# A change to a kernel

A Trainium2 kernel in raw Bass. Each change is traced through the code before it is run; then its result is given, and at the end why.

## The inputs

From the reference program:

~~~python
D_MODEL = 1024
BATCH = 1
SEQ = 512
DEPTH = 2
N_EVEN = (DEPTH + 1) // 2
N_ODD = DEPTH // 2
NSA_HEADS = 8
HEAD_DIM = 64
KV_GROUPS = 2
HEADS_PER_GROUP = NSA_HEADS // KV_GROUPS
N_BRANCH = 3
CMP_BLOCK = 32
CMP_STRIDE = 16
CMP_HIDDEN = 128
SEL_BLOCK = 64
SEL_TOPK = 8
WINDOW = 512
Q_BLOCK = 128
FORCE_BONUS = 1e4
NEG = -1e30
POOL_WIDTH = D_MODEL // 2
POOL_WINDOWS = (2, 4, 8, 16)
POOL_GROUPS = len(POOL_WINDOWS)
POOL_GROUP_DIM = POOL_WIDTH // POOL_GROUPS
NSA_WIDTH = NSA_HEADS * HEAD_DIM
KV_WIDTH = KV_GROUPS * HEAD_DIM
GATE_WIDTH = NSA_HEADS * N_BRANCH
IN_WIDTH = NSA_WIDTH + N_BRANCH * 2 * KV_WIDTH + GATE_WIDTH + POOL_WIDTH
MIX_WIDTH = NSA_WIDTH + POOL_WIDTH
CONV_WIDTH = 31
FFN_HIDDEN = -(-8 * D_MODEL // (3 * 256)) * 256
DEPTH_2 = 1
GLA_HEADS = 4
GLA_DK = 64
GLA_DV = 128
GLA_QK_DIM = GLA_HEADS * GLA_DK
GLA_V_DIM = GLA_HEADS * GLA_DV
GATE_RANK = 16
GATE_NORMALIZER = 16.0
CHUNK = 64
CONV_DIM = 512
CONV_WIDTH_2 = 3
IN_DIM = sum(IN_SPLITS)
def setup_inputs(seed=0):
    out = dict(first_inputs(seed))
    for name, value in second_inputs(seed + 1).items():
        if name != "x":
            out[name + "_2"] = value
    return out
def setup_inputs(seed=0):
    import zlib
    import numpy as np
    out = dict(_drawn_inputs(seed))
    spreads = {}
    factors = {'cmp_pos_k': 8.0,
     'conv_b_pw1': 3.768,
     'conv_ln_b': 4.489,
     'conv_b_pw2': 2.701,
     'b_gate_2': 3.8,
     'gn_g_2': 3.755,
     'ln3_g_2': 27.76}
    for name, (base, spread) in spreads.items():
        noise = np.random.default_rng([zlib.crc32(name.encode()), seed]).standard_normal(out[name].shape)
        drawn = base * np.exp(spread * noise) if base else spread * noise
        out[name] = __import__('jax').numpy.asarray(drawn.astype(out[name].dtype))
    for name, factor in factors.items():
        out[name] = (out[name] * factor).astype(out[name].dtype)
    return out
~~~

## The kernel

This version passes the check below. Parts that the changes do not touch are left out, as marked.

~~~python
from contextlib import ExitStack
import concourse.bass as bass
from concourse import mybir
F32 = mybir.dt.float32
F32R = mybir.dt.float32r
ALU = mybir.AluOpType
ACT = mybir.ActivationFunctionType
AXX = mybir.AxisListType.X
P = 128
S = 512
TB = S // P
D = 1024
KD = D // P
SLOT = 2048
NH, GR, HPG, DH = 8, 2, 4, 64
NCMP = 31
NCP = 32
FH = 2816
KF = FH // P
KHALF = KF // 2
IN1 = 1816
CONV = 31
CPAD = CONV - 1
PETAPS = 12
PPAD = 16
CH = 64
NCH = S // CH
GH, GDK, GDV = 4, 64, 128
LEVELS = (32, 16, 8, 4, 2, 1)
PHASES = [
# ... lines 31 to 36 left out
N0, T0, F0 = {}, {}, {}
_n = _t = _f = 0
for _name, _c, _per in PHASES:
    N0[_name], T0[_name], F0[_name] = _n, _t, _f
    _n, _t = _n + _c, _t + int(_c * _per)
    _f += _c if _per == 2 else 0
NPANEL, NTILE = _n, _t
PARAMS = [("mix_norm", 16), ("ffn_norm", 16), ("final_norm", 8), ("ln1_g_2", 8), ("ln2_g_2", 8), ("ln3_g_2", 8),
          ("lnf_g_2", 8), ("pool_scale", 4), ("conv_b_pw1", 16), ("conv_b_dw", 8), ("conv_ln_g", 8),
          ("conv_ln_b", 8), ("conv_b_pw2", 8), ("b_gate_2", 2), ("gn_g_2", 1)]
COL = {}
_c = 0
for _name, _k in PARAMS:
    COL[_name] = _c
# ... lines 51 to 55 left out
NORMS = [COL["mix_norm"], COL["ffn_norm"], COL["mix_norm"] + 8, COL["ffn_norm"] + 8, COL["final_norm"],
         COL["ln1_g_2"], COL["ln2_g_2"], COL["ln3_g_2"], COL["lnf_g_2"]]
NORMS.insert(3, None)
MIX, FFN1, CONVIN, LN, FFN2, FINAL, GLAIN, FFN3, PLE, OUT = range(10)
OFF = {3: 0, 2: 512, 0: 896, 1: 1024}
class Chain:
    def __init__(self, eng, sem):
        self.eng, self.sem, self.base, self.j = eng, sem, 0, 0
    def link(self, ins, behind=0):
# ... lines 65 to 67 left out
    def loop(self, i, per, first=0):
        self.before = self.base + self.j
# ... lines 70 to 73 left out
def program(nc, t):
    ctx = ExitStack()
    with ctx:
        def sb(name, shape, dt=F32):
            return ctx.enter_context(nc.sbuf_tensor(name, shape, dt))
        sems = {}
        def sem(name):
            if name not in sems:
                sems[name] = ctx.enter_context(nc.semaphore(name))
            return sems[name]
        raw = sb("raw", [P, 2, SLOT])
        whi = sb("whi", [P, 2, SLOT], F32R)
        wlo = sb("wlo", [P, 2, SLOT], F32R)
        x = sb("x", [P, KD, S])
        act_hi = sb("act_hi", [P, KD, S], F32R)
# ... lines 89 to 93 left out
        ident = sb("ident", [P, P])
        par = sb("par", [P, 4 * P])
# ... lines 96 to 99 left out
        t3 = sb("t3", [P, 2, S])
        wtap = sb("wtap", [P, 2, CONV])
        tok_rstd = wtap[:, 1, 0:TB]
        def region(parts):
            got = []
            with ExitStack() as r:
                for name, shape, dt in parts:
                    got.append(r.enter_context(nc.sbuf_tensor(name, shape, dt)))
            return got
        xt, prow = region([("xt", [P, TB, D], F32), ("prow", [P, 4, P], F32)])
        (q_hi, q_lo, k_hi, k_lo, vf, v_tm, cmp_hi, cmp_lo, g_tm, kbd, kbd_hi, kbd_lo, vbd, ghid, w2c, cvalid, pinv, up,
         wsum, dist, slopes, biast, s_sb, pt, acc, mx, nmx, sm, rec, rg, cmx, csm,
         ) = region([
# ... lines 113 to 135 left out
        cbias = s_sb[:, 1, 0:TB * 256].rearrange("p (b c) -> p b c", b=TB)
# ... lines 137 to 148 left out
        (q2, k2, v2f, v2, gs, cbt, ccx, at, glr, wgu, la, la2, scan1, bc, qkd, glm, kdt, qe) = region([
            ("q2", [P, 2, S], F32), ("k2", [P, 2, S], F32), ("v2f", [P, GH, S], F32),
            ("v2", [P, TB, GH * GDV], F32), ("gs", [P, GH, S], F32), ("cbt", [P, 4, S], F32),
            ("ccx", [P, 2, 2 + S], F32), ("at", [P, GH, S], F32), ("glr", [16, S], F32), ("wgu", [16, 256], F32),
            ("la", [P, 2 * S], F32), ("la2", [P, 2 * S], F32), ("scan1", [P, 2 * S], F32),
            ("bc", [P, 2 * S], F32), ("qkd", [P, 2, 2 * S], F32), ("glm", [P, len(LEVELS), CH], F32),
# ... lines 155 to 158 left out
        osq = [sq[:, 0], sq[:, 1], dd[:, 0:S], dd[:, S:]]
        qd, kd = qkd[:, 0], qkd[:, 1]
        state = qkd[:, :, :].rearrange("p c (n v) -> p c n v", v=GDV)
        yt, ptok, pf_hi, pf_lo = region([("yt", [P, TB, D], F32), ("ptok", [P, TB, 256], F32),
                                         ("pf_hi", [P, 2, S], F32R), ("pf_lo", [P, 2, S], F32R)])
        ps = [ctx.enter_context(nc.psum_tensor(f"ps{i}", [P, S], F32)) for i in range(8)]
        raw_full = [sem("raw_full0"), sem("raw_full1")]
        hi_done, split_done = sem("hi_done"), sem("split_done")
        panel_done, tile_done, bank_free = sem("panel_done"), sem("tile_done"), sem("bank_free")
        def bank(tile):
            return ps[tile % 4]
        block = ctx.enter_context(nc.Block())
        @block.sync
        def _(sp):
            def load(n, slot, halves):
                if not (isinstance(n, int) and n < 2):
                    sp.wait_ge(split_done, n - 1)
                for dst, src in halves:
                    sp.dma_start(dst, src).then_inc(raw_full[slot], 16)
            def slot8(s):
                return raw[:, s].rearrange("p (k j c) -> p k j c", k=KD, j=2)
            def cols256(w, c0, s):
                v = w.rearrange("(k p) n -> p k n", p=P)
                r = raw[:, s].rearrange("p (k c) -> p k c", k=KD)
                return [(r[:, 0:4, :], v[:, 0:4, c0]), (r[:, 4:8, :], v[:, 4:8, c0])]
# ... lines 184 to 187 left out
            def straight(name, count, halves):
                for i in range(count):
                    n = N0[name] + i
                    load(n, n % 2, halves(i, n % 2))
            def looped(name, count, halves):
                with sp.Fori(0, count // 2) as i:
                    for j in range(2):
                        n = N0[name] + j
                        load(2 * i + n, n % 2, halves(2 * i + j, n % 2))
            sp.dma_start(ident[:, :], t["ident"]).then_inc(sem("ident_in"), 16)
            for b in range(TB):
                sp.dma_start(xt[:, b, :], t["x"][0, b * P:(b + 1) * P, :]).then_inc(sem("x_in"), 16)
            sp.wait_ge(sem("prow_zero"), 1)
            taps = t["conv_w_dw"][0].rearrange("j (m c) -> (j m) c", c=P)
            sp.dma_start(prow[:, 1, :], taps[0:P]).then_inc(sem("taps_in"), 16)
            sp.dma_start(prow[0:CONV * KD - P, 2, :], taps[P:CONV * KD]).then_inc(sem("taps_in"), 16)
            sp.dma_start(prow[0:12, 3, :], t["conv_w_2"][0].rearrange("j (m c) -> (j m) c", c=P))\
                .then_inc(sem("taps_in"), 16)
            for name, row in (("cmp_pos_k", 32), ("cmp_pos_v", 64)):
                sp.dma_start(prow[row:row + 16, 3, :], t[name][0].rearrange("(j b) c -> j (b c)", b=2))\
                    .then_inc(sem("taps_in"), 16)
            w = t["nsa_w_in"][0]
            straight("q", 2, lambda i, s: [
                (raw[:, s].rearrange("p (k r g c) -> p k r g c", k=KD, r=2, g=2)[:, :, r, g, :],
                 w.rearrange("(k p) n -> p k n", p=P)[:, :, (g * HPG + 2 * i + r) * DH:(g * HPG + 2 * i + r + 1) * DH])
                for r in range(2) for g in range(2)])
            straight("kvc", 1, lambda i, s: cols256(w, bass.ds(512, 256), s))
            straight("gate", 1, lambda i, s: [
                (slot8(s)[:, a:a + 4, 0, 0:24], w.rearrange("(k p) n -> p k n", p=P)[:, a:a + 4, 1280:1304])
# ... lines 217 to 228 left out
            def ffn(up, dn, wg, wu, wd, off):
                looped(up, KF, lambda i, s: pair2(wg, bass.ds(i * 128, 128), wu, bass.ds(off + i * 128, 128), s))
                wdv = wd.rearrange("(h k p) n -> p h k n", p=P, h=2)
                r = [raw[:, s, 0:KHALF * P].rearrange("p (k c) -> p k c", k=KHALF) for s in range(2)]
                n = N0[dn]
                with sp.Fori(0, KD) as m:
                    for h in range(2):
                        s = (n + h) % 2
                        load(2 * m + n + h, s, [
                            (r[s][:, 0:6, :], wdv[:, h, 0:6, bass.ds(m * P, P)]),
                            (r[s][:, 6:KHALF, :], wdv[:, h, 6:KHALF, bass.ds(m * P, P)])])
# ... lines 240 to 258 left out
            ffn("up3", "dn3", t["w_gate_upffn_2"][0], t["w_gate_upffn_2"][0], t["w_down_2"][0], FH)
            def ple(i, s):
                r = raw[:, s, 0:1280].rearrange("p (k c) -> p k c", c=P)
                return [(r[:, 0:8], t["w_ple_gate_2"][0].rearrange("(k p) n -> p k n", p=P)[:, :, bass.ds(i * P, P)]),
                        (r[:, 8:10], t["w_ple_proj_2"][0].rearrange("(k p) n -> p k n", p=P)[:, :, bass.ds(i * P, P)])]
            looped("ple", 8, ple)
            for b in range(TB):
                sp.wait_ge(sem("y_copied"), 2 * b + 2)
                sp.dma_start(t["out"][0, b * P:(b + 1) * P, :], yt[:, b, :]).then_inc(sem("y_out"), 16)
            sp.wait_ge(sem("y_out"), 16 * TB)
        @block.gpsimd
        def _(pool):
            pool.memset(ones[:, :], 1.0).then_inc(sem("ones_set"), 1)
            pool.wait_ge(sem("setup_copied"), 1 + KD)
            pool.memset(up[:, :, 0:PPAD], 0.0).then_inc(sem("att_zero"), 1)
            pool.memset(kbd[:, :], 0.0).then_inc(sem("att_zero"), 1)
            pool.memset(vbd[:, :, :], 0.0).then_inc(sem("att_zero"), 1)
            for dst, src in ((w2c[:, 0], t["cmp_k_w2"][0]), (w2c[:, 1], t["cmp_v_w2"][0]), (cbias[:, :, :], t["cbias"]),
                             (cvalid[:, :, :], t["cvalid"]), (dist[:, :], t["dist"]), (slopes[:, :], t["slopes"]),
                             (pinv[:, :], t["pinv"])):
                pool.dma_start(dst, src).then_inc(sem("att_consts"), 16)
# ... lines 280 to 287 left out
                    ins = pool.tensor_tensor(biases[r % 2][g], dist[:, :], slopes[:, c:c + 1].broadcast_to([P, S]),
                                             ALU.mult)
                ins.then_inc(sem("bias_set"), 1)
            biases_of(0)
            for gi in range(4):
                pool.wait_ge(bank_free, T0["u"] + gi + 5)
                src, lo, w = up[:, gi], 0, 2 << gi
# ... lines 295 to 338 left out
            pool.dma_start(wgu[:, :], t["w_gate_up_2"][0]).then_inc(sem("gla_consts"), 16)
            pool.dma_start(glm[:, :, :], t["glm"]).then_inc(sem("gla_consts"), 16)
# ... lines 341 to 356 left out
            def short_conv(k):
                pool.wait_ge(sem("ccx_ready"), k + 1)
                for tap in range(3):
                    col = COL["conv_w_2"] + tap * 4 + k
                    own.link(pool.tensor_tensor(t3[:, min(tap, 1)], ccx[:, k % 2, tap:tap + S],
                                                par[:, col:col + 1].broadcast_to([P, S]), ALU.mult))
                    if tap:
                        own.link(pool.tensor_tensor(t3[:, 0], t3[:, 0], t3[:, 1], ALU.add))
                pool.tensor_tensor(cbt[:, k], cbt[:, k], t3[:, 0], ALU.mult).then_inc(sem("yc_ready"), 1)
                pool.wait_ge(sem("yc_ready"), k + 1)
# ... lines 367 to 371 left out
            distance(6)
            short_conv(2)
            short_conv(3)
            pool.wait_ge(panel_done, N0["ple"])
            pool.dma_start(ptok[:, :, :], t["p_2"][0, 0].rearrange("(b p) c -> p b c", p=P))\
                .then_inc(sem("p_in"), 16)
        @block.scalar
        def _(act):
            seq = Chain(act, sem("act_seq"))
            def hi(n, i=0):
                act.wait_ge(raw_full[n % 2], 32 * i + 32 * (n // 2 + 2))
                if n >= 2:
                    act.wait_ge(panel_done, 2 * i + (n - 1))
                act.activation(whi[:, n % 2], raw[:, n % 2], ACT.Copy).then_inc(hi_done, 1)
            def square(q, k, src, kk=None):
                if q or k >= 2:
                    act.wait_ge(sem("sq_added"), k + (8 * q - 1))
                act.activation(sq[:, (k if kk is None else kk) % 2], src, ACT.Square).then_inc(sem("sq_ready"), 1)
            def cast(dst, src, name, scale=1.0):
                act.activation(dst, src, ACT.Copy, scale=scale).then_inc(sem(name), 1)
            def gain(q, k):
                return par[:, bass.ds(NORMS[q] + k, 1)]
            def root(q):
                act.wait_ge(sem("sumsq"), q + 1)
                act.activation(rstd[:, :], ps[4][:, :], ACT.Sqrt, bias=(eps5 if q == LN else eps6)[:, :],
                               scale=1.0 / D).then_inc(sem("std_ready"), 1)
            def root_tokens(q):
                act.wait_ge(sem("sumsq"), q + 1)
                act.activation(tok_rstd, ps[4][:, 0:TB], ACT.Sqrt, bias=(eps5 if q == LN else eps6)[:, :],
                               scale=1.0 / D).then_inc(sem("std_ready"), 1)
            act.wait_ge(sem("prow_zero"), 1)
            for name, rows in PARAMS:
                src = t[name].rearrange("a b -> (a b)") if len(t[name].shape) == 2 else t[name]
                act.dma_start(prow[COL[name]:COL[name] + rows, 0, :],
                              src.rearrange("(r c) -> r c", c=P)).then_inc(sem("params_in"), 16)
            hi(0)
            act.wait_ge(sem("consts_set"), 1)
            for k in range(2):
                act.wait_ge(sem("setup_copied"), k + 1)
                square(MIX, k, x[:, k])
            act.wait_ge(sem("setup_copied"), KD + 1)
            for k in range(KD):
                cast(act_hi[:, k], x[:, k], f"xhi{MIX}", gain(MIX, k))
                if k >= 2:
                    square(MIX, k, x[:, k])
            root(MIX)
            for i in range(2):
                hi(N0["q"] + i + 1)
                for k in (2 * i, 2 * i + 1):
                    act.wait_ge(bank_free, T0["q"] + k + 5)
                    cast(q_hi[:, k], q_f[:, k], "q_hi")
# ... lines 423 to 485 left out
            def late(q, name, extra=None):
                for i in range(4):
                    hi(N0[name] + i + 1)
                    for k in (2 * i, 2 * i + 1):
                        act.wait_ge(bank_free, T0[name] + k + 5)
                        square(q, k, x[:, k])
                act.wait_ge(panel_done, N0[name] + 4)
                for k in range(KD):
                    cast(act_hi[:, k], x[:, k], f"xhi{q}", gain(q, k))
# ... lines 495 to 591 left out
                cast(act_hi[:, h], t1[:, h % 2], "go_hi")
            late(FFN3, "mix2")
            ffn(2, FFN3, "up3", "dn3", PLE)
            root(PLE)
            for c in range(2):
                act.wait_ge(sem("pf_ready"), c + 1)
                cast(pf_hi[:, c], ps[5 + c][:, :], "pf_hi")
            def ple(i, j, more):
                if more:
                    hi(N0["ple"] + j + 1, i)
                act.wait_ge(bank_free, 4 * i + (T0["ple"] + 2 * j + 5))
                act.activation(t3[:, j], t1[:, j], ACT.Sigmoid).then_inc(sem("ple_sig"), 1)
                act.wait_ge(sem("ple_x"), 2 * i + (j + 1))
                square(OUT, 2 * i + j, x[:, bass.ds(2 * i + j, 1), :], j)
            with act.Fori(0, 3) as i:
                for j in range(2):
                    ple(i, j, True)
            ple(3, 0, True)
            ple(3, 1, False)
            root_tokens(OUT)
        @block.tensor
        def _(pe):
            def mm3(out, lhs, rhs, start, stop):
                pe.matmul(out, lhs[0], rhs[0], start=start, stop=False)
                pe.matmul(out, lhs[0], rhs[1], start=False, stop=False)
                return pe.matmul(out, lhs[1], rhs[0], start=False, stop=stop)
            def slot(n, k, width=256, c0=0):
                a = slice(k * width + c0, k * width + c0 + P)
                return whi[:, n % 2, a], wlo[:, n % 2, a]
            def act_k(k):
                return act_hi[:, k], act_lo[:, k]
            def tile(T, i4, lhs, rhs, ks, sig, start=True, stop=True, act_wait=None):
                if start:
                    pe.wait_ge(bank_free, i4 + (T + 1))
                for k in ks:
                    if act_wait:
                        pe.wait_ge(*(act_wait(k) if callable(act_wait) else (sem(act_wait), k + 1)))
                    ins = mm3(bank(T)[:, :], lhs(k), rhs(k), start and k == ks[0], stop and k == ks[-1])
                ins.then_inc(sig, 1)
            def panel2(name, j, i=0, lhs=None, act_wait=None, after=None, ks=range(KD)):
                n, T = N0[name] + j, T0[name] + 2 * j
                pe.wait_ge(split_done, 2 * i + (n + 1))
                for c in range(2):
                    f = lhs(n, c) if lhs else (lambda k: slot(n, k, 256, c * P))
                    tile(T + c, 4 * i, f, act_k, ks, panel_done if c else tile_done,
                         act_wait=act_wait if c == 0 else None)
                    if c == 0 and after:
                        after()
            def sumsq(q):
                pe.wait_ge(sem("sq_added"), 8 * q + 8)
                pe.matmul(ps[4][:, :], ones[:, :], sqacc[:, :], start=True, stop=True).then_inc(sem("sumsq"), 1)
            def sums_of_tokens(q):
                pe.wait_ge(sem("sq_added"), 8 * q + 8)
                for b in range(TB):
                    ins = pe.matmul(ps[4][:, b:b + 1], sqacc[:, b * P:(b + 1) * P], ones[:, 0:1], start=True, stop=True)
                ins.then_inc(sem("sumsq"), 1)
            def repeat_rstd(count):
                pe.wait_ge(sem("tok_inv"), count)
                for b in range(TB):
                    ins = pe.matmul(ps[5][:, b * P:(b + 1) * P], tok_rstd[:, b:b + 1].broadcast_to([P, P]),
                                    ident[:, :], start=True, stop=True)
                ins.then_inc(sem("rstd_repeated"), 1)
            pe.wait_ge(sem("ident_in"), 16)
            pe.wait_ge(sem("x_in"), 16 * TB)
            for k in range(KD):
                if k >= 4:
                    pe.wait_ge(sem("setup_copied"), k - 3)
                for b in range(TB):
                    ins = pe.transpose(ps[4 + k % 4][:, b * P:(b + 1) * P], xt[:, b, k * P:(k + 1) * P], ident[:, :])
                ins.then_inc(sem("setup_ready"), 1)
            pe.wait_ge(sem("params_in"), 16 * len(PARAMS))
            pe.wait_ge(sem("taps_in"), 16 * 5)
            pe.wait_ge(sem("setup_copied"), 5)
            for b in range(4):
                ins = pe.transpose(ps[4][:, b * P:(b + 1) * P], prow[:, b], ident[:, :])
            ins.then_inc(sem("setup_ready"), 1)
            pe.wait_ge(sem("ones_set"), 1)
            for i in range(2):
                panel2("q", i, act_wait=f"act{MIX}" if i == 0 else None,
                       after=(lambda: sumsq(MIX)) if i == 0 else None)
            panel2("kvc", 0)
            n = N0["gate"]
            pe.wait_ge(split_done, n + 1)
            tile(T0["gate"], 0, lambda k: slot(n, k), act_k, range(KD), panel_done)
            panel2("u", 0)
            pe.wait_ge(sem("gate_sig"), 1)
            for b in range(TB):
                ins = pe.transpose(ps[7][:, b * 24:(b + 1) * 24], gsig[:, b * P:(b + 1) * P], ident[0:24, 0:24])
            ins.then_inc(sem("gT_ready"), 1)
            panel2("u", 1)
            for j, name in enumerate(("ck", "cv")):
                n, T = N0[name], T0[name]
                pe.wait_ge(split_done, n + 1)
                pe.wait_ge(sem("cmp_lo"), j + 1)
                pe.wait_ge(bank_free, T + 1)
# ... lines 687 to 968 left out
            def ple(i, j, **kw):
                n, T = N0["ple"] + j, T0["ple"] + 2 * j
                pe.wait_ge(split_done, 2 * i + (n + 1))
                tile(T, 4 * i, lambda k: slot(n, k, P), act_k, range(KD), tile_done, act_wait=kw.get("act_wait"))
                if kw.get("act_wait"):
                    sumsq(PLE)
                    pe.wait_ge(sem("p_in"), 16)
                    for c in range(2):
                        for b in range(TB):
                            ins = pe.transpose(ps[5 + c][:, b * P:(b + 1) * P], ptok[:, b, c * P:(c + 1) * P],
                                               ident[:, :])
                        ins.then_inc(sem("pf_ready"), 1)
                    pe.wait_ge(sem("pf_done"), 2)
                tile(T + 1, 4 * i, lambda k: slot(n, KD + k, P), lambda k: (pf_hi[:, k], pf_lo[:, k]), range(2),
                     panel_done)
            ple(0, 0, act_wait=f"act{PLE}")
            ple(0, 1)
            with pe.Fori(1, 4) as i:
                for j in range(2):
                    ple(i, j)
            sums_of_tokens(OUT)
            repeat_rstd(4)
            pe.wait_ge(sem("y_ready"), KD)
            pe.wait_ge(bank_free, NTILE + 4)
            for b in range(TB):
                for c in range(2):
                    if b >= 2:
                        pe.wait_ge(sem("y_copied"), 2 * b + c - 3)
                    for k in range(4):
                        ins = pe.transpose(ps[(2 * b + c) % 4][:, k * P:(k + 1) * P],
                                           x[:, 4 * c + k, b * P:(b + 1) * P], ident[:, :])
                    ins.then_inc(sem("yT_ready"), 1)
        @block.vector
        def _(ve):
            seq = Chain(ve, sem("dve_seq"))
            def lo(n, i=0):
                ve.wait_ge(hi_done, 2 * i + (n + 1))
                ve.tensor_tensor(wlo[:, n % 2], raw[:, n % 2], whi[:, n % 2].bitcast(F32), ALU.subtract)\
                    .then_inc(split_done, 1)
            def first(name, j, i=0):
                ve.wait_ge(tile_done, 2 * i + (F0[name] + j + 1))
                return bank(T0[name] + 2 * j)
            def second(name, j, i=0):
                ve.wait_ge(panel_done, 2 * i + (N0[name] + j + 1))
                return bank(T0[name] + 2 * j + 1)
            def scaled(dst, src, parts=slice(0, P)):
                ve.tensor_tensor(dst, src[parts, :], rstd[parts, :], ALU.mult).then_inc(bank_free, 1)
            def add_square(q, k, kk=None):
                ve.wait_ge(sem("sq_ready"), k + (8 * q + 1))
                if q or k:
                    ve.wait_ge(sem("sq_added"), k + 8 * q)
                ve.tensor_tensor(sqacc[:, :], sqacc[:, :], sq[:, (k if kk is None else kk) % 2], ALU.add)\
                    .then_inc(sem("sq_added"), 1)
            def gain(q, k):
                return par[:, bass.ds(NORMS[q] + k, 1)]
            def low(dst, src, high, wait, count, sig, scale=None):
                ve.wait_ge(sem(wait), count)
                if scale is None:
                    ve.tensor_tensor(dst, src, high.bitcast(F32), ALU.subtract).then_inc(sem(sig), 1)
                else:
                    ve.scalar_tensor_tensor(out=dst, in0=src, scalar=scale, in1=high.bitcast(F32), op0=ALU.mult,
                                            op1=ALU.subtract).then_inc(sem(sig), 1)
            def low_norm(q, k):
                low(act_lo[:, k], x[:, k], act_hi[:, k], f"xhi{q}", k + 1, f"act{q}", gain(q, k))
            def inv(q):
                ve.wait_ge(sem("std_ready"), q + 1)
                ve.memset(sqacc[:, :], 0.0)
                seq.link(ve.reciprocal(rstd[:, :], rstd[:, :]))
            def inv_tokens(q, count):
# ... lines 1038 to 1041 left out
                if q == FINAL:
                    lo(N0["glr"] + 1)
                ve.wait_ge(sem("rstd_repeated"), count)
            ve.memset(prow[:, :, :], 0.0).then_inc(sem("prow_zero"), 1)
            ve.memset(eps6[:, :], 1e-6)
            ve.memset(eps5[:, :], 1e-5).then_inc(sem("consts_set"), 1)
            ve.memset(t1[:, :, :], 0.0).then_inc(bank_free, 4)
            ve.memset(t2[:, :, :], 0.0)
            ve.memset(t3[:, :, :], 0.0)
            seq.link(ve.memset(sqacc[:, :], 0.0))
            for k in range(KD):
                ve.wait_ge(sem("setup_ready"), k + 1)
                ve.tensor_copy(x[:, k], ps[4 + k % 4][:, :]).then_inc(sem("setup_copied"), 1)
            ve.wait_ge(sem("setup_ready"), KD + 1)
            ve.tensor_copy(par[:, :], ps[4][:, :]).then_inc(sem("setup_copied"), 1)
            ve.wait_ge(sem("setup_copied"), KD + 1)
            lo(0)
            for k in range(KD):
                low_norm(MIX, k)
                add_square(MIX, k)
            for i in range(2):
                lo(N0["q"] + i + 1)
                if i == 0:
                    inv(MIX)
                for c in range(2):
# ... lines 1067 to 1253 left out
            def late(q, name, bias=None):
                for i in range(4):
                    lo(N0[name] + i + 1)
                    for c in range(2):
                        k = 2 * i + c
                        src = (second if c else first)(name, i)
                        if bias is None:
                            ve.tensor_tensor(x[:, k], x[:, k], src[:, :], ALU.add).then_inc(bank_free, 1)
                        else:
                            ve.scalar_tensor_tensor(out=x[:, k], in0=src[:, :], scalar=par[:, bias + k:bias + k + 1],
                                                    in1=x[:, k], op0=ALU.add, op1=ALU.add).then_inc(bank_free, 1)
                        add_square(q, k)
                for k in range(KD):
                    low_norm(q, k)
# ... lines 1268 to 1514 left out
            low(act_lo[:, GH - 1], t1[:, (GH - 1) % 2], act_hi[:, GH - 1], "go_hi", GH, "go_lo")
            late(FFN3, "mix2")
            ffn(2, FFN3, "up3", "dn3", PLE)
            inv(PLE)
            for c in range(2):
                low(pf_lo[:, c], ps[5 + c][:, :], pf_hi[:, c], "pf_hi", c + 1, "pf_done")
            def ple(i, j, more):
                if more:
                    lo(N0["ple"] + j + 1, i)
                scaled(t1[:, j], first("ple", j, i))
                src = second("ple", j, i)
                ve.wait_ge(sem("ple_sig"), 2 * i + (j + 1))
                ve.tensor_tensor(t2[:, j], src[:, :], t3[:, j], ALU.mult).then_inc(bank_free, 1)
                ve.wait_ge(bank_free, 4 * i + (T0["ple"] + 2 * j + 6))
                xk = x[:, bass.ds(2 * i + j, 1), :]
                ve.tensor_tensor(xk, xk, t2[:, j], ALU.add).then_inc(sem("ple_x"), 1)
                add_square(OUT, 2 * i + j, j)
            with ve.Fori(0, 3) as i:
                for j in range(2):
                    ple(i, j, True)
            ple(3, 0, True)
            ple(3, 1, False)
            inv_tokens(OUT, 4)
            for k in range(KD):
                ve.scalar_tensor_tensor(out=x[:, k], in0=x[:, k], scalar=gain(OUT, k), in1=ps[5][:, :],
                                        op0=ALU.mult, op1=ALU.mult).then_inc(sem("y_ready"), 1)
            for b in range(TB):
                for c in range(2):
                    ve.wait_ge(sem("yT_ready"), 2 * b + c + 1)
                    ve.tensor_copy(yt[:, b, c * S:(c + 1) * S], ps[(2 * b + c) % 4][:, :]).then_inc(sem("y_copied"), 1)
_CONSTS = ["ident", "dist", "slopes", "cbias", "cvalid", "pinv", "glm"]
_INS = ["x", "mix_norm", "ffn_norm", "nsa_w_in", "cmp_pos_k", "cmp_pos_v", "cmp_k_w1", "cmp_k_w2", "cmp_v_w1",
        "cmp_v_w2", "pool_w", "pool_scale", "mix_w_out", "conv_w_pw1", "conv_b_pw1", "conv_w_dw", "conv_b_dw",
        "conv_ln_g", "conv_ln_b", "conv_w_pw2", "conv_b_pw2", "ffn_w_gate", "ffn_w_up", "ffn_w_down", "final_norm",
        "p_2", "ln1_g_2", "w_in_2", "w_gate_up_2", "b_gate_2", "conv_w_2", "gn_g_2", "w_out_2", "ln2_g_2",
        "w_gate_upffn_2", "w_down_2", "ln3_g_2", "w_ple_gate_2", "w_ple_proj_2", "lnf_g_2"]
def constants():
    import numpy as np
    f = np.float32
# ... lines 1554 to 1561 left out
    glm = np.zeros((P, len(LEVELS), CH), f)
# ... lines 1563 to 1572 left out
        "pinv": np.broadcast_to(1.0 / np.arange(1, PPAD + 1), (P, PPAD)).astype(f),
        "glm": glm,
    }
def kernel(**inputs):
    import numpy as _np
    import concourse.bacc as _bacc
    from concourse.bass_utils import run_bass_kernel_spmd as _run
    nc = _bacc.Bacc("TRN2", target_bir_lowering=False, num_devices=1)
    arrays, tensors = {}, {}
    consts = constants()
    for name in _INS + _CONSTS:
        a = _np.ascontiguousarray(consts[name] if name in consts else inputs[name])
        arrays[f"in_{name}_dram"] = a
        tensors[name] = nc.dram_tensor(f"in_{name}_dram", a.shape, mybir.dt.from_np(a.dtype), kind="ExternalInput").ap()
    tensors["out"] = nc.dram_tensor("out_0_dram", (1, S, D), F32, kind="ExternalOutput").ap()
    program(nc, tensors)
    r = _run(nc, [arrays], core_ids=[0])
    return r.results[0]["out_0_dram"]
~~~

## The check

Each version is built for the chip and then run in the instruction-level simulator with its race detector on. The run must end, and the outputs must be finite and agree with the reference within bounds. A version can fail by a data race, a semaphore race, a deadlock, NaN or inf, wrong values, a read of memory that it has not written, or a refusal by the build. The simulator fills memory that was never written with NaN and refuses most reads of bytes that still belong to an earlier tile.

## Change 1, to the kernel above

~~~diff
--- before.py
+++ after.py
@@ -106,7 +106,6 @@
                 for name, shape, dt in parts:
                     got.append(r.enter_context(nc.sbuf_tensor(name, shape, dt)))
             return got
-        xt, prow = region([("xt", [P, TB, D], F32), ("prow", [P, 4, P], F32)])
         (q_hi, q_lo, k_hi, k_lo, vf, v_tm, cmp_hi, cmp_lo, g_tm, kbd, kbd_hi, kbd_lo, vbd, ghid, w2c, cvalid, pinv, up,
          wsum, dist, slopes, biast, s_sb, pt, acc, mx, nmx, sm, rec, rg, cmx, csm,
          ) = region([
@@ -159,8 +158,7 @@
         osq = [sq[:, 0], sq[:, 1], dd[:, 0:S], dd[:, S:]]
         qd, kd = qkd[:, 0], qkd[:, 1]
         state = qkd[:, :, :].rearrange("p c (n v) -> p c n v", v=GDV)
-        yt, ptok, pf_hi, pf_lo = region([("yt", [P, TB, D], F32), ("ptok", [P, TB, 256], F32),
-                                         ("pf_hi", [P, 2, S], F32R), ("pf_lo", [P, 2, S], F32R)])
+        pf_hi, pf_lo = region([("pf_hi", [P, 2, S], F32R), ("pf_lo", [P, 2, S], F32R)])
         ps = [ctx.enter_context(nc.psum_tensor(f"ps{i}", [P, S], F32)) for i in range(8)]
         raw_full = [sem("raw_full0"), sem("raw_full1")]
         hi_done, split_done = sem("hi_done"), sem("split_done")
@@ -194,23 +192,15 @@
                     for j in range(2):
                         n = N0[name] + j
                         load(2 * i + n, n % 2, halves(2 * i + j, n % 2))
+            w = t["nsa_w_in"][0]
+            first_w = cols256(w, bass.ds(0, 256), 0)
+            sp.dma_start(par[:, 0:P], t["par"][:, 0:P]).then_inc(sem("gains_in"), 16)
+            sp.dma_start(*first_w[0]).then_inc(sem("w0_in"), 16)
+            sp.dma_start(*first_w[1]).then_inc(sem("w1_in"), 16)
+            sp.dma_start(x[:, 6:8, :], t["x"][:, 6:8, :]).then_inc(sem("x3_in"), 16)
+            load(1, 1, cols256(w, bass.ds(256, 256), 1))
+            sp.dma_start(par[:, P:], t["par"][:, P:]).then_inc(sem("par_in"), 16)
             sp.dma_start(ident[:, :], t["ident"]).then_inc(sem("ident_in"), 16)
-            for b in range(TB):
-                sp.dma_start(xt[:, b, :], t["x"][0, b * P:(b + 1) * P, :]).then_inc(sem("x_in"), 16)
-            sp.wait_ge(sem("prow_zero"), 1)
-            taps = t["conv_w_dw"][0].rearrange("j (m c) -> (j m) c", c=P)
-            sp.dma_start(prow[:, 1, :], taps[0:P]).then_inc(sem("taps_in"), 16)
-            sp.dma_start(prow[0:CONV * KD - P, 2, :], taps[P:CONV * KD]).then_inc(sem("taps_in"), 16)
-            sp.dma_start(prow[0:12, 3, :], t["conv_w_2"][0].rearrange("j (m c) -> (j m) c", c=P))\
-                .then_inc(sem("taps_in"), 16)
-            for name, row in (("cmp_pos_k", 32), ("cmp_pos_v", 64)):
-                sp.dma_start(prow[row:row + 16, 3, :], t[name][0].rearrange("(j b) c -> j (b c)", b=2))\
-                    .then_inc(sem("taps_in"), 16)
-            w = t["nsa_w_in"][0]
-            straight("q", 2, lambda i, s: [
-                (raw[:, s].rearrange("p (k r g c) -> p k r g c", k=KD, r=2, g=2)[:, :, r, g, :],
-                 w.rearrange("(k p) n -> p k n", p=P)[:, :, (g * HPG + 2 * i + r) * DH:(g * HPG + 2 * i + r + 1) * DH])
-                for r in range(2) for g in range(2)])
             straight("kvc", 1, lambda i, s: cols256(w, bass.ds(512, 256), s))
             straight("gate", 1, lambda i, s: [
                 (slot8(s)[:, a:a + 4, 0, 0:24], w.rearrange("(k p) n -> p k n", p=P)[:, a:a + 4, 1280:1304])
@@ -262,17 +252,17 @@
                 return [(r[:, 0:8], t["w_ple_gate_2"][0].rearrange("(k p) n -> p k n", p=P)[:, :, bass.ds(i * P, P)]),
                         (r[:, 8:10], t["w_ple_proj_2"][0].rearrange("(k p) n -> p k n", p=P)[:, :, bass.ds(i * P, P)])]
             looped("ple", 8, ple)
-            for b in range(TB):
-                sp.wait_ge(sem("y_copied"), 2 * b + 2)
-                sp.dma_start(t["out"][0, b * P:(b + 1) * P, :], yt[:, b, :]).then_inc(sem("y_out"), 16)
-            sp.wait_ge(sem("y_out"), 16 * TB)
+            for k in range(KD):
+                sp.wait_ge(sem("y_ready"), k + 1)
+                sp.dma_start(t["out"][:, k, :], x[:, k, :]).then_inc(sem("y_out"), 16)
+            sp.wait_ge(sem("y_out"), 16 * KD)
         @block.gpsimd
         def _(pool):
             pool.memset(ones[:, :], 1.0).then_inc(sem("ones_set"), 1)
-            pool.wait_ge(sem("setup_copied"), 1 + KD)
             pool.memset(up[:, :, 0:PPAD], 0.0).then_inc(sem("att_zero"), 1)
             pool.memset(kbd[:, :], 0.0).then_inc(sem("att_zero"), 1)
             pool.memset(vbd[:, :, :], 0.0).then_inc(sem("att_zero"), 1)
+            pool.wait_ge(sem("x3_in"), 16)
             for dst, src in ((w2c[:, 0], t["cmp_k_w2"][0]), (w2c[:, 1], t["cmp_v_w2"][0]), (cbias[:, :, :], t["cbias"]),
                              (cvalid[:, :, :], t["cvalid"]), (dist[:, :], t["dist"]), (slopes[:, :], t["slopes"]),
                              (pinv[:, :], t["pinv"])):
@@ -288,6 +278,7 @@
                     ins = pool.tensor_tensor(biases[r % 2][g], dist[:, :], slopes[:, c:c + 1].broadcast_to([P, S]),
                                              ALU.mult)
                 ins.then_inc(sem("bias_set"), 1)
+            pool.wait_ge(bank_free, T0["q"] + 8)
             biases_of(0)
             for gi in range(4):
                 pool.wait_ge(bank_free, T0["u"] + gi + 5)
@@ -372,17 +363,16 @@
             distance(6)
             short_conv(2)
             short_conv(3)
-            pool.wait_ge(panel_done, N0["ple"])
-            pool.dma_start(ptok[:, :, :], t["p_2"][0, 0].rearrange("(b p) c -> p b c", p=P))\
-                .then_inc(sem("p_in"), 16)
+            pool.wait_ge(panel_done, N0["dn3"] + 2)
+            pool.dma_start(t3[:, :, :], t["p_2"]).then_inc(sem("p_in"), 16)
         @block.scalar
         def _(act):
             seq = Chain(act, sem("act_seq"))
-            def hi(n, i=0):
-                act.wait_ge(raw_full[n % 2], 32 * i + 32 * (n // 2 + 2))
+            def hi(n, i=0, cols=SLOT):
+                act.wait_ge(raw_full[n % 2], 32 * i + 32 * ((n + 1) // 2))
                 if n >= 2:
                     act.wait_ge(panel_done, 2 * i + (n - 1))
-                act.activation(whi[:, n % 2], raw[:, n % 2], ACT.Copy).then_inc(hi_done, 1)
+                act.activation(whi[:, n % 2, 0:cols], raw[:, n % 2, 0:cols], ACT.Copy).then_inc(hi_done, 1)
             def square(q, k, src, kk=None):
                 if q or k >= 2:
                     act.wait_ge(sem("sq_added"), k + (8 * q - 1))
@@ -399,24 +389,24 @@
                 act.wait_ge(sem("sumsq"), q + 1)
                 act.activation(tok_rstd, ps[4][:, 0:TB], ACT.Sqrt, bias=(eps5 if q == LN else eps6)[:, :],
                                scale=1.0 / D).then_inc(sem("std_ready"), 1)
-            act.wait_ge(sem("prow_zero"), 1)
-            for name, rows in PARAMS:
-                src = t[name].rearrange("a b -> (a b)") if len(t[name].shape) == 2 else t[name]
-                act.dma_start(prow[COL[name]:COL[name] + rows, 0, :],
-                              src.rearrange("(r c) -> r c", c=P)).then_inc(sem("params_in"), 16)
-            hi(0)
+            for c in range(3):
+                act.dma_start(x[:, 2 * c:2 * c + 2, :], t["x"][:, 2 * c:2 * c + 2, :]).then_inc(sem(f"x{c}_in"), 16)
+            act.wait_ge(sem("gains_in"), 16)
+            for half in range(2):
+                act.wait_ge(sem(f"w{half}_in"), 16)
+                a = slice(half * SLOT // 2, (half + 1) * SLOT // 2)
+                act.activation(whi[:, 0, a], raw[:, 0, a], ACT.Copy).then_inc(hi_done if half else sem("w0_hi"), 1)
+                for k in range(4 * half, 4 * half + 4):
+                    if k % 2 == 0:
+                        act.wait_ge(sem(f"x{k // 2}_in"), 16)
+                    cast(act_hi[:, k], x[:, k], f"xhi{MIX}", gain(MIX, k))
+            hi(N0["q"] + 1)
             act.wait_ge(sem("consts_set"), 1)
-            for k in range(2):
-                act.wait_ge(sem("setup_copied"), k + 1)
+            for k in range(KD):
                 square(MIX, k, x[:, k])
-            act.wait_ge(sem("setup_copied"), KD + 1)
-            for k in range(KD):
-                cast(act_hi[:, k], x[:, k], f"xhi{MIX}", gain(MIX, k))
-                if k >= 2:
-                    square(MIX, k, x[:, k])
+            hi(N0["q"] + 2)
             root(MIX)
             for i in range(2):
-                hi(N0["q"] + i + 1)
                 for k in (2 * i, 2 * i + 1):
                     act.wait_ge(bank_free, T0["q"] + k + 5)
                     cast(q_hi[:, k], q_f[:, k], "q_hi")
@@ -592,13 +582,15 @@
                 cast(act_hi[:, h], t1[:, h % 2], "go_hi")
             late(FFN3, "mix2")
             ffn(2, FFN3, "up3", "dn3", PLE)
+            act.wait_ge(sem("p_in"), 16)
+            act.wait_ge(panel_done, N0["ple"])
+            for c in range(2):
+                cast(pf_hi[:, c], t3[:, c], "pf_hi")
+            hi(N0["ple"] + 1, cols=10 * P)
             root(PLE)
-            for c in range(2):
-                act.wait_ge(sem("pf_ready"), c + 1)
-                cast(pf_hi[:, c], ps[5 + c][:, :], "pf_hi")
             def ple(i, j, more):
                 if more:
-                    hi(N0["ple"] + j + 1, i)
+                    hi(N0["ple"] + j + 1, i, cols=10 * P)
                 act.wait_ge(bank_free, 4 * i + (T0["ple"] + 2 * j + 5))
                 act.activation(t3[:, j], t1[:, j], ACT.Sigmoid).then_inc(sem("ple_sig"), 1)
                 act.wait_ge(sem("ple_x"), 2 * i + (j + 1))
@@ -620,14 +612,15 @@
                 return whi[:, n % 2, a], wlo[:, n % 2, a]
             def act_k(k):
                 return act_hi[:, k], act_lo[:, k]
-            def tile(T, i4, lhs, rhs, ks, sig, start=True, stop=True, act_wait=None):
+            def tile(T, i4, lhs, rhs, ks, sig, start=True, stop=True, act_wait=None, last=True):
                 if start:
                     pe.wait_ge(bank_free, i4 + (T + 1))
                 for k in ks:
                     if act_wait:
                         pe.wait_ge(*(act_wait(k) if callable(act_wait) else (sem(act_wait), k + 1)))
                     ins = mm3(bank(T)[:, :], lhs(k), rhs(k), start and k == ks[0], stop and k == ks[-1])
-                ins.then_inc(sig, 1)
+                if last:
+                    ins.then_inc(sig, 1)
             def panel2(name, j, i=0, lhs=None, act_wait=None, after=None, ks=range(KD)):
                 n, T = N0[name] + j, T0[name] + 2 * j
                 pe.wait_ge(split_done, 2 * i + (n + 1))
@@ -651,30 +644,21 @@
                     ins = pe.matmul(ps[5][:, b * P:(b + 1) * P], tok_rstd[:, b:b + 1].broadcast_to([P, P]),
                                     ident[:, :], start=True, stop=True)
                 ins.then_inc(sem("rstd_repeated"), 1)
-            pe.wait_ge(sem("ident_in"), 16)
-            pe.wait_ge(sem("x_in"), 16 * TB)
-            for k in range(KD):
-                if k >= 4:
-                    pe.wait_ge(sem("setup_copied"), k - 3)
-                for b in range(TB):
-                    ins = pe.transpose(ps[4 + k % 4][:, b * P:(b + 1) * P], xt[:, b, k * P:(k + 1) * P], ident[:, :])
-                ins.then_inc(sem("setup_ready"), 1)
-            pe.wait_ge(sem("params_in"), 16 * len(PARAMS))
-            pe.wait_ge(sem("taps_in"), 16 * 5)
-            pe.wait_ge(sem("setup_copied"), 5)
-            for b in range(4):
-                ins = pe.transpose(ps[4][:, b * P:(b + 1) * P], prow[:, b], ident[:, :])
-            ins.then_inc(sem("setup_ready"), 1)
             pe.wait_ge(sem("ones_set"), 1)
-            for i in range(2):
-                panel2("q", i, act_wait=f"act{MIX}" if i == 0 else None,
-                       after=(lambda: sumsq(MIX)) if i == 0 else None)
+            pe.wait_ge(sem("w0_lo"), 1)
+            tile(T0["q"], 0, lambda k: slot(0, k), act_k, range(4), tile_done, stop=False, act_wait=f"act{MIX}",
+                 last=False)
+            pe.wait_ge(split_done, 1)
+            tile(T0["q"], 0, lambda k: slot(0, k), act_k, range(4, KD), tile_done, start=False, act_wait=f"act{MIX}")
+            tile(T0["q"] + 1, 0, lambda k: slot(0, k, 256, P), act_k, range(KD), panel_done)
+            panel2("q", 1, after=lambda: sumsq(MIX))
             panel2("kvc", 0)
             n = N0["gate"]
             pe.wait_ge(split_done, n + 1)
             tile(T0["gate"], 0, lambda k: slot(n, k), act_k, range(KD), panel_done)
             panel2("u", 0)
             pe.wait_ge(sem("gate_sig"), 1)
+            pe.wait_ge(sem("ident_in"), 16)
             for b in range(TB):
                 ins = pe.transpose(ps[7][:, b * 24:(b + 1) * 24], gsig[:, b * P:(b + 1) * P], ident[0:24, 0:24])
             ins.then_inc(sem("gT_ready"), 1)
@@ -972,12 +956,6 @@
                 tile(T, 4 * i, lambda k: slot(n, k, P), act_k, range(KD), tile_done, act_wait=kw.get("act_wait"))
                 if kw.get("act_wait"):
                     sumsq(PLE)
-                    pe.wait_ge(sem("p_in"), 16)
-                    for c in range(2):
-                        for b in range(TB):
-                            ins = pe.transpose(ps[5 + c][:, b * P:(b + 1) * P], ptok[:, b, c * P:(c + 1) * P],
-                                               ident[:, :])
-                        ins.then_inc(sem("pf_ready"), 1)
                     pe.wait_ge(sem("pf_done"), 2)
                 tile(T + 1, 4 * i, lambda k: slot(n, KD + k, P), lambda k: (pf_hi[:, k], pf_lo[:, k]), range(2),
                      panel_done)
@@ -988,22 +966,13 @@
                     ple(i, j)
             sums_of_tokens(OUT)
             repeat_rstd(4)
-            pe.wait_ge(sem("y_ready"), KD)
-            pe.wait_ge(bank_free, NTILE + 4)
-            for b in range(TB):
-                for c in range(2):
-                    if b >= 2:
-                        pe.wait_ge(sem("y_copied"), 2 * b + c - 3)
-                    for k in range(4):
-                        ins = pe.transpose(ps[(2 * b + c) % 4][:, k * P:(k + 1) * P],
-                                           x[:, 4 * c + k, b * P:(b + 1) * P], ident[:, :])
-                    ins.then_inc(sem("yT_ready"), 1)
         @block.vector
         def _(ve):
             seq = Chain(ve, sem("dve_seq"))
-            def lo(n, i=0):
+            def lo(n, i=0, cols=SLOT):
                 ve.wait_ge(hi_done, 2 * i + (n + 1))
-                ve.tensor_tensor(wlo[:, n % 2], raw[:, n % 2], whi[:, n % 2].bitcast(F32), ALU.subtract)\
+                a = slice(0, cols)
+                ve.tensor_tensor(wlo[:, n % 2, a], raw[:, n % 2, a], whi[:, n % 2, a].bitcast(F32), ALU.subtract)\
                     .then_inc(split_done, 1)
             def first(name, j, i=0):
                 ve.wait_ge(tile_done, 2 * i + (F0[name] + j + 1))
@@ -1042,25 +1011,28 @@
                 if q == FINAL:
                     lo(N0["glr"] + 1)
                 ve.wait_ge(sem("rstd_repeated"), count)
-            ve.memset(prow[:, :, :], 0.0).then_inc(sem("prow_zero"), 1)
             ve.memset(eps6[:, :], 1e-6)
             ve.memset(eps5[:, :], 1e-5).then_inc(sem("consts_set"), 1)
             ve.memset(t1[:, :, :], 0.0).then_inc(bank_free, 4)
             ve.memset(t2[:, :, :], 0.0)
             ve.memset(t3[:, :, :], 0.0)
             seq.link(ve.memset(sqacc[:, :], 0.0))
+            ve.wait_ge(sem("gains_in"), 16)
+            for half in range(2):
+                a = slice(half * SLOT // 2, (half + 1) * SLOT // 2)
+                ve.wait_ge(hi_done if half else sem("w0_hi"), 1)
+                ve.tensor_tensor(wlo[:, 0, a], raw[:, 0, a], whi[:, 0, a].bitcast(F32), ALU.subtract)\
+                    .then_inc(split_done if half else sem("w0_lo"), 1)
+                for k in range(4 * half, 4 * half + 4):
+                    if k % 2 == 0:
+                        ve.wait_ge(sem(f"x{k // 2}_in"), 16)
+                    low_norm(MIX, k)
+            lo(N0["q"] + 1)
             for k in range(KD):
-                ve.wait_ge(sem("setup_ready"), k + 1)
-                ve.tensor_copy(x[:, k], ps[4 + k % 4][:, :]).then_inc(sem("setup_copied"), 1)
-            ve.wait_ge(sem("setup_ready"), KD + 1)
-            ve.tensor_copy(par[:, :], ps[4][:, :]).then_inc(sem("setup_copied"), 1)
-            ve.wait_ge(sem("setup_copied"), KD + 1)
-            lo(0)
-            for k in range(KD):
-                low_norm(MIX, k)
                 add_square(MIX, k)
+            lo(N0["q"] + 2)
+            ve.wait_ge(sem("par_in"), 16)
             for i in range(2):
-                lo(N0["q"] + i + 1)
                 if i == 0:
                     inv(MIX)
                 for c in range(2):
@@ -1515,12 +1487,14 @@
             low(act_lo[:, GH - 1], t1[:, (GH - 1) % 2], act_hi[:, GH - 1], "go_hi", GH, "go_lo")
             late(FFN3, "mix2")
             ffn(2, FFN3, "up3", "dn3", PLE)
+            ve.wait_ge(sem("p_in"), 16)
+            for c in range(2):
+                low(pf_lo[:, c], t3[:, c], pf_hi[:, c], "pf_hi", c + 1, "pf_done")
+            lo(N0["ple"] + 1, cols=10 * P)
             inv(PLE)
-            for c in range(2):
-                low(pf_lo[:, c], ps[5 + c][:, :], pf_hi[:, c], "pf_hi", c + 1, "pf_done")
             def ple(i, j, more):
                 if more:
-                    lo(N0["ple"] + j + 1, i)
+                    lo(N0["ple"] + j + 1, i, cols=10 * P)
                 scaled(t1[:, j], first("ple", j, i))
                 src = second("ple", j, i)
                 ve.wait_ge(sem("ple_sig"), 2 * i + (j + 1))
@@ -1538,16 +1512,10 @@
             for k in range(KD):
                 ve.scalar_tensor_tensor(out=x[:, k], in0=x[:, k], scalar=gain(OUT, k), in1=ps[5][:, :],
                                         op0=ALU.mult, op1=ALU.mult).then_inc(sem("y_ready"), 1)
-            for b in range(TB):
-                for c in range(2):
-                    ve.wait_ge(sem("yT_ready"), 2 * b + c + 1)
-                    ve.tensor_copy(yt[:, b, c * S:(c + 1) * S], ps[(2 * b + c) % 4][:, :]).then_inc(sem("y_copied"), 1)
-_CONSTS = ["ident", "dist", "slopes", "cbias", "cvalid", "pinv", "glm"]
-_INS = ["x", "mix_norm", "ffn_norm", "nsa_w_in", "cmp_pos_k", "cmp_pos_v", "cmp_k_w1", "cmp_k_w2", "cmp_v_w1",
-        "cmp_v_w2", "pool_w", "pool_scale", "mix_w_out", "conv_w_pw1", "conv_b_pw1", "conv_w_dw", "conv_b_dw",
-        "conv_ln_g", "conv_ln_b", "conv_w_pw2", "conv_b_pw2", "ffn_w_gate", "ffn_w_up", "ffn_w_down", "final_norm",
-        "p_2", "ln1_g_2", "w_in_2", "w_gate_up_2", "b_gate_2", "conv_w_2", "gn_g_2", "w_out_2", "ln2_g_2",
-        "w_gate_upffn_2", "w_down_2", "ln3_g_2", "w_ple_gate_2", "w_ple_proj_2", "lnf_g_2"]
+_CONSTS = ["par", "ident", "dist", "slopes", "cbias", "cvalid", "pinv", "glm"]
+_INS = ["x", "nsa_w_in", "cmp_k_w1", "cmp_k_w2", "cmp_v_w1", "cmp_v_w2", "pool_w", "mix_w_out", "conv_w_pw1",
+        "conv_w_pw2", "ffn_w_gate", "ffn_w_up", "ffn_w_down", "p_2", "w_in_2", "w_gate_up_2", "w_out_2",
+        "w_gate_upffn_2", "w_down_2", "w_ple_gate_2", "w_ple_proj_2"]
 def constants():
     import numpy as np
     f = np.float32
@@ -1573,18 +1541,36 @@
         "pinv": np.broadcast_to(1.0 / np.arange(1, PPAD + 1), (P, PPAD)).astype(f),
         "glm": glm,
     }
+def columns(inputs):
+    import numpy as np
+    rows = np.zeros((4 * P, P), np.float32)
+    def put(first, a):
+        a = np.asarray(a).reshape(-1, P)
+        rows[first:first + len(a)] = a
+    for name, count in PARAMS:
+        put(COL[name], inputs[name])
+    for name in ("conv_w_dw", "conv_w_2", "cmp_pos_k", "cmp_pos_v"):
+        put(COL[name], inputs[name])
+    return rows.T
+def laid_out(name, a):
+    if name in ("x", "p_2"):
+        return a.reshape(S, -1, P).transpose(2, 1, 0)
+    if name == "nsa_w_in":
+        a = a.copy()
+        a[0, :, 0:NH * DH] = a[0, :, 0:NH * DH].reshape(D, GR, HPG, DH).transpose(0, 2, 1, 3).reshape(D, NH * DH)
+    return a
 def kernel(**inputs):
     import numpy as _np
     import concourse.bacc as _bacc
     from concourse.bass_utils import run_bass_kernel_spmd as _run
     nc = _bacc.Bacc("TRN2", target_bir_lowering=False, num_devices=1)
     arrays, tensors = {}, {}
-    consts = constants()
+    consts = {**constants(), "par": columns(inputs)}
     for name in _INS + _CONSTS:
-        a = _np.ascontiguousarray(consts[name] if name in consts else inputs[name])
+        a = _np.ascontiguousarray(consts[name] if name in consts else laid_out(name, inputs[name]))
         arrays[f"in_{name}_dram"] = a
         tensors[name] = nc.dram_tensor(f"in_{name}_dram", a.shape, mybir.dt.from_np(a.dtype), kind="ExternalInput").ap()
-    tensors["out"] = nc.dram_tensor("out_0_dram", (1, S, D), F32, kind="ExternalOutput").ap()
+    tensors["out"] = nc.dram_tensor("out_0_dram", (P, KD, S), F32, kind="ExternalOutput").ap()
     program(nc, tensors)
     r = _run(nc, [arrays], core_ids=[0])
-    return r.results[0]["out_0_dram"]
+    return _np.ascontiguousarray(r.results[0]["out_0_dram"].transpose(2, 1, 0).reshape(1, S, D))
~~~

### Trace

**1. Hunks in order.**
- Regions: `xt`, `prow`, `yt`, `ptok` removed; `pf_hi`, `pf_lo` remain.
- SP: `par`, panel 0 halves, `x[:, 6:8]` and panel 1 loaded directly; `ident` later; the output is stored from `x` under `y_ready`.
- Pool: `setup_copied` wait removed; `x3_in` and a `bank_free` wait added; `p_2` goes to `t3`.
- ACT: the `raw_full` count changes; x loads; split panel 0; both q `hi` calls hoisted; in the tail, `pf_hi` casts from `t3` and `hi(N0["ple"] + 1, ...)` added.
- PE: setup transposes removed; the first q tile is split in two; `ident_in` wait moved; the pf and output transposes removed.
- DVE: mirrors ACT, including an added `lo(N0["ple"] + 1, ...)`; output copies removed.
- Host: `columns`, `laid_out`, new input list, output transposed back.

**2. Host layouts.** x becomes `[P, KD, S]` with x[p,k,s] = x[s, 128k+p], the layout that the removed transposes produced. `p_2` becomes [128, 2, 512], the shape of `t3`. For q, the old slot held (k, r, g, c) for head 4g+2i+r. The new columns are ordered (h, g, c), so panel i = columns 256i..256i+255 = h in {2i, 2i+1}, and the two agree. `columns` builds 512 rows and transposes them to [128, 512], as `par`. The `COL` entries for taps stand in omitted lines. `laid_out` assigns into `a.copy()`, which needs a numpy array; the printed lines do not show the caller's type.

**3. `raw_full` counts.** Panel 0 uses `w0_in`/`w1_in`, so slot 0 gets nothing from it. Panel 1: slot 1 reaches 32, wait 32*((1+1)//2)=32. Panel 2: slot 0 reaches 32, wait 32*(3//2)=32. Panel 3: slot 1 reaches 64, wait 64. Panel 4: 64 and 64. The counts agree, and each pair of panels adds 32 per slot.

**4. Split panel 0.** Does the PE read bytes before they exist? k=0..3 at width 256 covers columns 0..1023, exactly half 0, guarded by `w0_lo`, which follows `w0_hi`. Half 1 is guarded by `split_done` 1. The accumulation has `start` only at k=0 and `stop` only at k=7; the first part signals nothing because `last=False`, and the second part raises `tile_done` once. Tile 1 raises `panel_done` to 1. Closed.

**5. Early liveness.** ACT: w0, casts 0-3, w1, casts 4-7, `hi(1)`, squares, `hi(2)`, `root`. `hi(2)` needs `panel_done` 1, which needs only panel 0, so no squares. PE panel 1 needs `split_done` 2 from `lo(1)`, then `sumsq` needs eight `sq_added`. DVE does `lo(1)`, the adds, then `lo(2)` with `hi_done` 3. Then `panel2("kvc")` asks for `split_done` 3 and `bank_free` 5, raised by the evacuation after `inv(MIX)`. No cycle. SP issues every setup load before its first wait (`load(2)` on `split_done` 1).

**6. Removed waits.** `par[:, 0:P]` is covered by `gains_in` on ACT and DVE. The other columns are covered by `par_in` on DVE before any q evacuation; Pool's `bank_free` wait of T0["q"]+8 = 8 (4 initial + 4 q tiles) and ACT's `bank_free` waits then follow it. `ident_in` is waited for before the first remaining use on PE. Pool's early memsets of `up`, `kbd`, `vbd` meet no `xt` any more. `biases_of` is partly left out.

**7. Tail: `t3` and `pf`.** Pool loads `t3` after `panel_done` N0["dn3"]+2. ACT and DVE wait for `p_in`. PE waits for `pf_done` 2 before tile T+1. The ACT Sigmoid overwrites `t3[:, j]` after a `bank_free` increment that DVE makes after its `low` reads. The hidden body of `ffn` decides other `t3` users; nothing printed conflicts.

**8. Tail: the added `hi` and `lo`.** Let n0 = N0["ple"]. How many times is each ple panel split? The unchanged ACT lines are `with act.Fori(0, 3) as i: for j in range(2): ple(i, j, True)`, `ple(3, 0, True)`, `ple(3, 1, False)`, and `ple` calls `hi(N0["ple"] + j + 1, i, cols=10 * P)`. By hand: i=0 gives n0+1, n0+2; i=1 gives n0+3, n0+4; i=2 gives n0+5, n0+6; then `ple(3, 0)` gives n0+7. That is seven calls. Eight panels exist, and PE's last wait is `split_done` 6+n0+2 = n0+8. In the passing version panel n0 is therefore split before the loop, in the left-out `ffn`, which the change does not touch. The new `hi(N0["ple"] + 1, cols=10 * P)` before `root(PLE)` makes n0+1 a second time; DVE likewise adds `lo(N0["ple"] + 1, cols=10 * P)` before `inv(PLE)` and keeps its loop. Panel n0+1 is split twice, and `hi_done` and `split_done` run one too high.

**9. What orders the second split of n0+1?** Slot b = (n0+1)%2.
- First `hi`: `hi_done` = n0+2. First `lo`: waits n0+2, `split_done` = n0+2.
- SP `load(n0+3)` into `raw[:, b]` waits `split_done` n0+2, now met. Its DMAs may write slot b.
- ACT then does `root(PLE)`, waiting for `sumsq`, and in `ple(0, 0)` repeats `hi(n0+1)`. Its waits (`raw_full[b]` at the old count, `panel_done` n0) are already met. It reads `raw[:, b, 0:1280]` while the DMAs of n0+3 write it: nothing orders the two.
- The same instruction writes `whi[:, b, 0:1280]`. PE `ple(0, 1)` waits only for `split_done` n0+2, already met by the first `lo`, and reads `whi[:, b]`. The required `panel_done` n0 does not cover panel n0+1, so this pair is unordered too.
- DVE's second `lo(n0+1)` waits `hi_done` n0+2, also already met, so it can read `whi[:, b]` during ACT's rewrite and write `wlo[:, b]` under PE.

Does an unseen wait close it? Both printed `hi` and `lo` bodies show every wait. `root` and `inv` sit before the second copies and follow `sumsq`, not the DMA or panel n0+1. The Trainium skill's overview of the architecture says engines run in parallel and synchronize only through semaphores, so unsynchronized access to one memory is a real hazard.

**10. Further effect.** With the counts one high, `lo(n0+2)` waits for `hi_done` n0+3, which the second `hi(n0+1)` satisfies, so later splits may read stale `whi`. Wrong weights would follow, but the unordered accesses come first. No wait gains an unreachable value, since the counts are only too high; a hang is not indicated.

**11. Output path.** DVE writes `x[:, k]` with `y_ready` k+1, and SP stores after it; the last wait is 16*8 = 128. Closed.

**12. Weighing.** The early half closes on counts and layouts. The doubled split of panel n0+1 leaves raw slot b shared by a DMA write and an ACT read, and `whi` slot b by an ACT write and PE reads, with every relevant wait already met. The absence of ordering holds on every schedule. The forecast is a data race report in the ple phase, ahead of any wrong values.

Verdict before the run: it fails with a data race (chance of passing: 6 in 100).

### Result

The version failed with a data race.

~~~text
RaceCondition: Single-core race (core 0)
READ(raw) without proper synchronization with prior op WRITE(raw) that updates raw_full1 to 2576, but this READ only waited on raw_full1 >= 2560. The prior op is SDMA packets on HWDGE queue of SP (qSPDynamicHW) engines 0,1,2,3,4,5,6,7,8,9,10,11,12,13,14,15 (#326 on engine 0).
Prior Instruction I-534 :  SP DMACopy out=[dt.float32@raw_set+2048:[[4096, 128], [128, 8], [1, 128]], R64[SP_bcreg0_lo:SP_bcreg0_hi]] in=[dt.float32@in_w_ple_gate_2_dram_set:R[SP_tmp_532][[1024, 128], [131072, 8], [1, 128]], R64[SP_bcreg0_lo:SP_bcreg0_hi]] queue=qSPDynamicHW mode=Copy oob_is_err=True cce_op=AluOpType.bypass single_packet=False ant_dge_precooked=True  update:S[raw_full1]+=16
Current Instruction I-2130 : ACT Activation wait:S[panel_done]>=R[Activation_tmp_2127] out=[dt.float32r@whi_set+2048:[[4096, 128], [1, 1280]]] in=[dt.float32@raw_set+2048:[[4096, 128], [1, 1280]], 0, 1, 0] func=ActivationFunctionType.Copy  update:S[hi_done]++1
~~~

## Trying a fix

Steps 8 and 9 found this: the repeated split of panel N0["ple"] + 1, I-2130 on ACT, waited only for raw_full1 2560, while I-534 on SP, the first DMA of the slot's next panel, raises it to 2576. The repair must keep the early split and shift the later ones.

~~~diff
--- before.py
+++ after.py
@@ -591,5 +591,5 @@
             def ple(i, j, more):
                 if more:
-                    hi(N0["ple"] + j + 1, i, cols=10 * P)
+                    hi(N0["ple"] + j + 2, i, cols=10 * P)
                 act.wait_ge(bank_free, 4 * i + (T0["ple"] + 2 * j + 5))
                 act.activation(t3[:, j], t1[:, j], ACT.Sigmoid).then_inc(sem("ple_sig"), 1)
@@ -599,5 +599,5 @@
                 for j in range(2):
                     ple(i, j, True)
-            ple(3, 0, True)
+            ple(3, 0, False)
             ple(3, 1, False)
             root_tokens(OUT)
@@ -1495,5 +1495,5 @@
             def ple(i, j, more):
                 if more:
-                    lo(N0["ple"] + j + 1, i, cols=10 * P)
+                    lo(N0["ple"] + j + 2, i, cols=10 * P)
                 scaled(t1[:, j], first("ple", j, i))
                 src = second("ple", j, i)
@@ -1507,5 +1507,5 @@
                 for j in range(2):
                     ple(i, j, True)
-            ple(3, 0, True)
+            ple(3, 0, False)
             ple(3, 1, False)
             inv_tokens(OUT, 4)
~~~

With n0 = N0["ple"], the early calls split n0+1 and the three loop rounds split n0+2 to n0+7, each once, so split_done ends at the n0+8 that PE wants. Each hi now waits for the panel of its own round; PE's tiles there need only earlier evacuations and splits, so no cycle arises. A hidden fault in the t3 sharing, the output or the host layouts remains possible. Chance of passing: 89 in 100.

The patched version passed the check.

The run confirms that no fault is left that the simulator reports; the patched version was not run on a chip. The patch cures the fault and keeps the early split. It gives up an overlap: in the ple loop, DVE evacuates a panel's first tile only once the whole panel is done. "waited only for raw_full1 2560": I-2130 also waits on `panel_done`. "need only earlier evacuations and splits": the first panel also waits for `act{PLE}`, `sq_added` and `pf_done`.

## Why change 1 failed

The deciding rule comes from the message, and from the Trainium skill's overview: engines synchronize only through semaphores. A wait for a count already reached puts what follows it after the increments it counts; it gives no order against a DMA that the same semaphore counts later.

Before the change, panel n0+1 (n0 = `N0["ple"]`) was split once, inside `ple(0, 0)`. `split_done` reached n0+2 only after that `hi` and `lo`, so the refill by SP came after the slot's last read.

The chip could be harmed too: raw bytes may be read during a DMA write, and surplus counts let later waits pass early.

The trace in hindsight. The forecast was right, by the reported cause. Step 8 decided it with the doubled split, and step 9 named the pair.

One false step: 9, "PE `ple(0, 1)` waits only for `split_done` n0+2". Its tiles also wait for `bank_free`, T0+3 and T0+4 with T0 = `T0["ple"]`; neither orders ACT's rewrite, so the finding stands.

Step 8 inferred from the left-out `ffn` that panel n0 is split there, and the results agree. The pass of the patched version settles the open doubts of step 2 (array type, `COL` entries), step 6 (`biases_of`) and step 7 (`t3` inside `ffn`) for the simulator only. The `whi` race and the stale splits of steps 9 and 10 were not reported; the patched version splits each panel once and lacks them.

To carry over. When a software-pipelined split is hoisted ahead of a loop, list the panel numbers made before, in and after the loop. A repeated producer re-reads a slot that its own first completion already released for refilling, and its old wait counts do not hold it back.
